# A change to a kernel

A Trainium2 kernel in raw Bass. Each change is traced through the code before it is run; then its result is given, and at the end why.

## The inputs

From the reference program:

~~~python
D_MODEL = 1024
BATCH = 1
SEQ = 256
DEPTH = 2
PL_DIM = 256
N_EVEN = (DEPTH + 1) // 2
N_ODD = DEPTH // 2
CONV_A_WIDTH = D_MODEL
CONV_A_KERNEL = 3
GDN_HEADS = 8
GDN_HEAD_DIM = 128
GDN_WIDTH = GDN_HEADS * GDN_HEAD_DIM
GDN_CONV_KERNEL = 4
GDN_CHUNK = 64
HGRN_HEAD_DIM = 128
HGRN_WIDTH = 2 * D_MODEL
HGRN_HEADS = HGRN_WIDTH // HGRN_HEAD_DIM
HGRN_CHUNK = 32
EVEN_IN = 4 * CONV_A_WIDTH + 4 * GDN_WIDTH + 2 * GDN_HEADS
EVEN_MIX = CONV_A_WIDTH + GDN_WIDTH
ODD_IN = 4 * HGRN_WIDTH
ODD_MIX = HGRN_WIDTH
DEEPNORM_ALPHA = (2.0 * DEPTH) ** 0.25
DEEPNORM_BETA = (8.0 * DEPTH) ** -0.25
NORM_EPS = 1e-5
DEPTH_2 = 1
N_MIXERS = 3
RMS_EPS = 1e-6
BLOCK = 128
NEG = -1e30
SWA_HEAD_DIM = 64
SWA_HEADS = D_MODEL // SWA_HEAD_DIM
SWA_KV_HEADS = SWA_HEADS // 8
SWA_GROUP = SWA_HEADS // SWA_KV_HEADS
WINDOW = 128
SB_HEAD_DIM = 64
SB_HEADS = D_MODEL // SB_HEAD_DIM
RET_QK_DIM = 256
RET_HEADS = D_MODEL // RET_QK_DIM
RET_V_DIM = 2 * RET_QK_DIM
D_FF = 4 * D_MODEL
def setup_inputs(seed=0):
    out = dict(first_inputs(seed))
    for name, value in second_inputs(seed + 1).items():
        if name != "x":
            out[name + "_2"] = value
    return out
def setup_inputs(seed=0):
    import zlib
    import numpy as np
    out = dict(_drawn_inputs(seed))
    spreads = {}
    factors = {'gdn_norm_g': 8.0,
     'lower_bounds': 8.0,
     'hgrn_norm_g': 8.0,
     'attn_norm_2': 6.432,
     'mlp_norm_2': 9.416,
     'final_norm_2': 8.113,
     'swa_sinks_2': 8.0}
    for name, (base, spread) in spreads.items():
        noise = np.random.default_rng([zlib.crc32(name.encode()), seed]).standard_normal(out[name].shape)
        drawn = base * np.exp(spread * noise) if base else spread * noise
        out[name] = __import__('jax').numpy.asarray(drawn.astype(out[name].dtype))
    for name, factor in factors.items():
        out[name] = (out[name] * factor).astype(out[name].dtype)
    return out
~~~

## The kernel

This version passes the check below. Parts that the changes do not touch are left out, as marked.

~~~python
from contextlib import ExitStack
import concourse.bass as bass
from concourse import mybir
F32 = mybir.dt.float32
F32R = mybir.dt.float32r
I32 = mybir.dt.int32
ALU = mybir.AluOpType
ACT = mybir.ActivationFunctionType
AX_X = mybir.AxisListType.X
P = 128
T = 256
NT = T // P
# ... lines 13 to 29 left out
LEVELS = [1, 2, 4, 8, 16, 32, 64]
# ... lines 31 to 35 left out
TABLE = TAIL + KT * 16
C_ID, C_UPTO, C_AFTER, C_ONES = 0, P, 2 * P, 3 * P
C_NEG = 4 * P
# ... lines 39 to 58 left out
def load_list():
# ... lines 60 to 64 left out
    out = [(name, pair, 0, 0) for pair in range(GH // 2) for name in GD_PARTS]
    out += chunks("hcbz", 0, KT) + out_projection("out_even")
    out += [("pl", 0, 0, 0)] + chunks("gate", 0, 2)
    out += [(name, pair, 0, 0) for pair in range(HH // 2) for name in HG_PARTS] + out_projection("out_odd")
# ... lines 69 to 113 left out
def pe_step(half, s, g):
    return half * len(PE_STEPS) + PE_STEPS.index((s, g)) + 1
def dve_step(half, s, g):
    return half * len(DVE_STEPS) + DVE_STEPS.index((s, g)) + 1
# ... lines 118 to 121 left out
def build(nc, a, units, x_turned, p_turned, table, consts, out):
    with ExitStack() as ctx:
        def sem(name):
            return ctx.enter_context(nc.semaphore(name))
        def sb(name, shape, dt=F32, stack=ctx):
            return stack.enter_context(nc.sbuf_tensor(name, shape, dt))
# ... lines 128 to 131 left out
        columns = sb("columns", [P, TABLE])
        colA = columns[:, 0:STACK_A]
        colB = columns[:, STACK_A:STACK_A + STACK_B]
        gate_rows = columns[:, GATE_ROWS:GATE_ROWS + 2 * GH].rearrange("p (r h) -> p r h", r=2)
        sink_row = columns[:, SINKS:SINKS + AH]
        tail_w = columns[:, TAIL:TABLE].rearrange("p (k c) -> p k c", k=KT)
# ... lines 138 to 143 left out
        ctx.enter_context(nc.sbuf_tensor("quarter_ahead", [P, (192 - used) % 256 // 4], F32))
# ... lines 145 to 147 left out
        ctx.enter_context(nc.sbuf_tensor("in_step", [P, 8], F32))
# ... lines 149 to 159 left out
        ident = con[:, C_ID:C_ID + P]
        upto = con[:, C_UPTO:C_UPTO + P]
        after = con[:, C_AFTER:C_AFTER + P]
        ones = con[:, C_ONES:C_ONES + P]
        neg = {s: con[:, C_NEG + i * 64:C_NEG + (i + 1) * 64] for i, s in enumerate(LEVELS[:6])}
# ... lines 165 to 169 left out
        with ExitStack() as ph:
# ... lines 171 to 180 left out
            EL = sb("EL", [P, 2, 4 * P], stack=ph)
            AT = sb("AT", [P, 2, 4 * P], stack=ph)
            LT = sb("LT", [P, 2, 4 * P], stack=ph)
            XN = sb("XN", [P, 2, 4 * P], stack=ph)
# ... lines 185 to 225 left out
        low_banks = ctx.enter_context(nc.psum_tensor("bank01", [P, 1024], F32))
        SB = [low_banks[:, 0:512], low_banks[:, 512:1024]]
        high_banks = ctx.enter_context(nc.psum_tensor("bank23", [P, 1024], F32))
        SB += [high_banks[:, 0:512], high_banks[:, 512:1024]]
# ... lines 230 to 278 left out
        gdn_products = sem("gdn_products")
        gdn_vector = sem("gdn_vector")
        gdn_exp = sem("gdn_exp")
        gdn_squares = sem("gdn_squares")
        gdn_level = sem("gdn_level")
# ... lines 284 to 352 left out
        vec_chain, act_chain = sem("vec_chain"), sem("act_chain")
# ... lines 354 to 363 left out
        block = ctx.enter_context(nc.Block())
        @block.sync
        def _(sp):
# ... lines 367 to 371 left out
            for u in range(1, SPLITS):
# ... lines 373 to 380 left out
                if u == 2:
                    sp.dma_start(columns[:, :], table).then_inc(columns_loaded, 16)
# ... lines 383 to 392 left out
        @block.gpsimd
# ... lines 394 to 423 left out
        @block.tensor
        def _(pe):
            at = {"unit": 0}
# ... lines 427 to 434 left out
            def unit_ready(u=None):
                if u is None:
                    u = at["unit"]
                    at["unit"] += 1
# ... lines 439 to 473 left out
            def part_transposes(layer, c, t, signal):
                bank = pair_of(OUT[layer], c)[t]
                for j in range(4):
                    k = 4 * c + j
                    last = pe.transpose(bank[:, j * P:(j + 1) * P], xtok[:, t, k * P:(k + 1) * P], ident)
# ... lines 479 to 486 left out
            def layer_tail(layer):
                first = at["unit"] - SKEW
                at["unit"] = FIRST_SPLIT[("gate", 2 * layer, 0)] + 8
                for t in range(NT):
                    for n in range(SKEW, 16):
# ... lines 492 to 497 left out
                        elif q == 3:
# ... lines 499 to 511 left out
                for c in range(2):
                    for t in range(NT):
                        for q in range(4):
# ... lines 515 to 518 left out
                            elif q == 3:
# ... lines 520 to 527 left out
                                x2_transposes(layer, 1, 0)
            def tail():
                pe.wait_ge(tail_low, 1)
                for k in range(KT):
                    last = three(SB[1][0:16, 0:T], (tail_hi[:, k, :], tail_lo[:, k, :]), (x_hi[:, k, :], x_lo[:, k, :]),
                                 start=(k == 0), stop=(k == KT - 1))
                last.then_inc(tail_out, 1)
            def tail_turn():
                pe.wait_ge(tail_rows, 1)
                for t in range(NT):
                    last = pe.transpose(SB[1][:, T + 16 * t:T + 16 * t + 16], hs[0:16, t * P:(t + 1) * P], ident[0:16, 0:16])
                last.then_inc(tail_turned, 1)
            def wide_unit(half, bank, xh, xl, tokens_out=False, u=None):
                if u is None:
                    u = at["unit"]
                    at["unit"] += 1
                if u == 0:
                    pe.wait_ge(early_low, 1)
                else:
                    pe.wait_ge(lo_done, u + 1)
                wh, wl = [w[:, u % NSPL, :].rearrange("p (k c) -> p k c", k=4) for w in (whi, wlo)]
                for kk in range(4):
                    k = 4 * half + kk
                    if u == 0 and kk == 2:
                        pe.wait_ge(lo_done, 1)
                        pe.wait_ge(x_ready, 2)
                    elif u < EARLY and kk == 2:
                        pe.wait_ge(early_low, u + 1)
                    for j in range(2):
                        cols = slice(j * P, (j + 1) * P)
                        if tokens_out:
                            ops = (xh[:, k, cols], xl[:, k, cols]), (wh[:, kk, :], wl[:, kk, :])
                        else:
                            ops = (wh[:, kk, cols], wl[:, kk, cols]), (xh[:, k, :], xl[:, k, :])
                        last = three(bank[:, j * T:(j + 1) * T], *ops, start=(k == 0 and j == 0), stop=(k == KT - 1))
                return last
            def gd_dense(n):
                m = SWAPPED.get(n, n)
                p, part, half = m // 8, GD_PARTS[m // 2 % 4], m % 2
                group = "gd_kq" if part in ("gd_k", "gd_q") else "gd_vz"
                if n % 4 == 0:
                    group_start(group, p)
                if n < 4:
                    pe.wait_ge(x_ready, 1 if n == 0 else 2 * half + 2)
                wide_unit(half, pair_of(group, p)[1 if part in ("gd_q", "gd_z") else 0], x_hi, x_lo).then_inc(split_used, 1)
            def k_sums_of(p):
                if p == 0:
                    pe.wait_ge(rest_loaded, 16)
                pe.wait_ge(k_squares, p + 1)
                bank = pair_of("gd_kq", p)[0]
                for i in range(2):
                    for t in range(NT):
                        last = pe.matmul(bank[:, 2 * i + t:2 * i + t + 1], cv[:, 0, i * T + t * P:i * T + (t + 1) * P], ones[:, 0:1],
                                         start=True, stop=True)
                last.then_inc(k_sums, 1)
            def gate_sums_of():
                pe.wait_ge(gates_ready, 1)
                pe.matmul(SB[3][:, 0:GH], after, gt[:, 5, 0, :], start=True, stop=True)
                pe.matmul(SB[3][:, GH:2 * GH], upto, gt[:, 5, 1, :], start=True, stop=True).then_inc(gate_sums, 1)
            def unit(g_buf, u):
                return g_buf[:, u * P:(u + 1) * P]
            def block(g_buf, u, b, first=0):
# ... lines 590 to 595 stand in the diff
                        continue
                    A, B = SB[2 * g], SB[2 * g + 1]
                    tok = slice(g * P, (g + 1) * P)
                    heads = [4 * half + u for u in range(4)]
                    if s == 0:
                        pe.wait_ge(gdn_gates, half + 1)
                        if half == 0:
                            pe.wait_ge(gate_exp, 1)
                        else:
                            pe.wait_ge(gdn_vector, dve_step(0, 20, g))
                    elif s == 1:
                        pe.wait_ge(conv_silu, 3 * (2 * half + 1) + 2)
                        pe.wait_ge(gdn_vector, dve_step(half, 0, g))
                    elif s == 3:
                        pe.wait_ge(conv_silu, 3 * (2 * half + 2))
                        pe.wait_ge(gdn_vector, dve_step(half, 2, g))
                    elif s < 17:
                        pe.wait_ge(gdn_vector, dve_step(half, s - 1, g))
                    elif s == 17:
                        pe.wait_ge(gdn_vector, dve_step(half, 16, 0))
                    elif s == 18:
                        pe.wait_ge(gdn_vector, dve_step(half, 17, 0))
                    elif s == 19:
                        pe.wait_ge(gdn_vector, dve_step(half, 18, 1))
                    else:
                        pe.wait_ge(gdn_both, 2 * half + g + 1)
                    for u, h in enumerate(heads):
                        o = slice(u * P, (u + 1) * P)
                        if s == 0:
                            pe.matmul(A[:, o], upto, unit(GAF[:, g, :], u), start=True, stop=True)
                            last = pe.matmul(B[:, o], unit(GAF[:, g, :], u), upto, start=True, stop=True)
                        elif s == 1:
                            pe.matmul(A[:, o], kT[:, h, tok], kT[:, h, tok], start=True, stop=True)
                            last = pe.matmul(B[:, o], kT[:, h, tok], qT[:, h, tok], start=True, stop=True)
                        elif s == 2:
                            last = pe.transpose(A[:, o], unit(EL[:, g, :], u), ident)
                            if g == 1:
                                last = pe.matmul(B[:, o], gt[:, 5, 1, h:h + 1].broadcast_to([P, P]), upto, start=True, stop=True)
                        elif s == 3:
                            pe.transpose(A[:, o], kT[:, h, tok], ident)
                            last = pe.transpose(B[:, o], vT[:, h, tok], ident)
                        elif s == 14:
# ... lines 638 to 651 stand in the diff
                            last = pe.matmul(A[:, o], unit(KX[:, 1, :], u), unit(XT[:, 1, :], u), start=True, stop=True)
                        elif s == 17:
                            last = pe.matmul(B[:, o], unit(KX[:, 0, :], u), unit(XN[:, 0, :], u), start=True, stop=True)
                        elif s == 18:
                            pe.matmul(A[:, o], unit(XT[:, 1, :], u), unit(VB[:, 1, :], u), start=True, stop=False)
# ... lines 657 to 663 stand in the diff
                        for j in range(2):
                            u = 2 * g + j
                            pe.matmul(A[:, j * T:j * T + P], unit(XN[:, 0, :], u), unit(AT[:, 0, :], u), start=True, stop=True)
                            pe.matmul(A[:, j * T + P:(j + 1) * T], unit(LT[:, 0, :], u), unit(QD, u), start=True, stop=False)
                            last = pe.matmul(A[:, j * T + P:(j + 1) * T], unit(XN[:, 1, :], u), unit(AT[:, 1, :], u), start=False, stop=True)
                    if s == 20:
                        last = pe.matmul(B[:, :], ones, EL[:, g, :], start=True, stop=True)
                    last.then_inc(gdn_products, 1)
            def out_unit(name, n):
                g = n // 8
                c, q = (n // 4 % 2, n % 4) if g == 0 else (n // 2 % 2, n % 2 + 2 * (n // 4 % 2))
                if g == 0 and q == 0:
                    group_start(name, c)
                xh, xl = ((ya_hi, ya_lo), (yb_hi, yb_lo))[g]
                if name == "out_even":
                    pe.wait_ge(ya_ready if g == 0 else gdn_ready, 2 * q + 2 if g == 0 else q + 1)
                else:
                    pe.wait_ge(hg_ready, 4 * g + q + 1)
                token_unit(name, c, q, xh, xl, g == 0 and q == 0, g == 1 and q == 3).then_inc(split_used, 1)
            for n in range(GD_STEPS):
                if n < FIRST_YA:
                    gd_dense(n)
                elif n < FIRST_OUT:
                    dense_feature("hcbz", (n - FIRST_YA) // 4, n % 4, x_hi, x_lo)
                else:
                    out_unit("out_even", n - FIRST_OUT)
                if n == 8:
                    tail()
                if n == 11:
                    tail_turn()
                if n == 14:
                    gate_sums_of()
                if n < FIRST_YA and n % 8 == 5:
                    k_sums_of(n // 8)
                if n in GDN_AT:
                    gdn(*GDN_AT[n])
            layer_tail(0)
            def tokens_of(buf, par, i, t):
                return buf[:, par, i * T + t * P:i * T + (t + 1) * P]
            def hg_dense(g):
                p, part, half = g // 8, HG_PARTS[g // 2 % 4], g % 2
                group = "qf" if part in ("hg_f", "hg_q") else "vz"
                if g % 4 == 0:
                    group_start(group, p)
                if g < 4:
                    pe.wait_ge(x2_ready, 2 * half + 2)
                at["unit"] += 1
                last = wide_unit(half, pair_of(group, p)[1 if part in ("hg_f", "hg_z") else 0], x_hi, x_lo, part == "hg_v",
                                 u=FIRST_SPLIT[("hg_f", 0, 0)] + g)
                if g == 1:
                    last.then_inc(split_used, 2)
                elif g != 2:
                    last.then_inc(split_used, 1)
            def hg_diagonal(p):
                pe.wait_ge(hg_q, p + 1)
                if p > 0:
                    pe.wait_ge(hg_picked, 5 * p)
                    pe.wait_ge(hg_cross, p)
                for u in range(4):
                    for b in range(2):
                        rows = slice(64 * b, 64 * b + 64)
                        last = pe.matmul(SB[1][rows, u * 64:(u + 1) * 64], tokens_of(hk, p % 2, u // 2, u % 2)[:, rows],
                                         tokens_of(q0, p % 2, u // 2, u % 2)[:, rows], start=True, stop=True)
# ... lines 727 to 754 left out
            def hg_out(p):
# ... lines 756 to 760 left out
                for i in range(2):
                    v0, v1 = unit(vtok[:, par, :], i), unit(vtok[:, par, :], 2 + i)
                    pe.matmul(SB[3][:, i * T:i * T + P], v0, unit(AA[:, par, :], 2 * i), start=True, stop=True)
                    pe.matmul(SB[3][:, i * T + P:(i + 1) * T], v0, unit(CR[:, par, :], i), start=True, stop=False)
                    last = pe.matmul(SB[3][:, i * T + P:(i + 1) * T], v1, unit(AA[:, par, :], 2 * i + 1), start=False, stop=True)
# ... lines 766 to 792 left out
            def root_row():
                for i in range(NT):
                    last = pe.matmul(SB[0][:, i * P:(i + 1) * P], mv[:, i, 2:3].broadcast_to([P, P]), ident, start=True, stop=True)
# ... lines 796 to 829 left out
            def mlp_transposes(c, t):
                pe.wait_ge(r_done, 2 * c + t + 1)
                bank = pair_of("o_att", c)[t]
                for j in range(4):
                    k = 4 * c + j
                    last = pe.transpose(bank[:, j * P:(j + 1) * P], xtok[:, t, k * P:(k + 1) * P], ident)
# ... lines 836 to 839 left out
            for t in range(11):
# ... lines 841 to 854 left out
                if 2 <= t < 10:
# ... lines 856 to 859 left out
                    for j in range(6):
                        b = high_banks[:, j * P:(j + 1) * P]
                        head, block_ = (j // 2, j % 2) if j < 4 else (j - 4, 2)
                        last = pe.transpose(b, score_block(r, head, block_), ident)
# ... lines 864 to 877 left out
            first = at["unit"]
            at["unit"] += 4
            for t, c, q in ((0, 0, 2), (1, 0, 2), (0, 0, 3), (1, 0, 3), (0, 1, 2), (0, 1, 3), (1, 1, 2), (1, 1, 3)):
# ... lines 881 to 884 left out
                elif q == 3:
# ... lines 886 to 920 left out
            first = at["unit"]
            for t in range(NT):
                for n in range(32 - DOWN_SKEW, 32):
# ... lines 924 to 939 left out
                    elif t == 1:
                        last.then_inc(split_used, 1)
        @block.scalar
        def _(act):
            raised = {}
            at = {"unit": 0}
            def link(ins, sem_=act_chain):
                ins.then_inc(sem_, 1)
                settle(sem_)
# ... lines 949 to 955 left out
            def split_until(end):
                while at["unit"] < min(end, SPLITS):
                    u = at["unit"]
# ... lines 959 to 964 left out
                    at["unit"] += 1
# ... lines 966 to 1048 left out
            def gdn(half, s):
                for g in range(2):
                    A, B = SB[2 * g], SB[2 * g + 1]
                    if s == 0:
                        act.wait_ge(gdn_products, pe_step(half, 0, g))
                        link(act.activation(A[:, :], A[:, :], ACT.Exp))
                        act.activation(B[:, :], B[:, :], ACT.Exp).then_inc(gdn_exp, 1)
                        settle(gdn_exp)
                    if s == 2 and g == 1:
                        act.wait_ge(gdn_products, pe_step(half, 2, 1))
                        act.activation(B[:, :], B[:, :], ACT.Exp).then_inc(gdn_exp, 1)
                        settle(gdn_exp)
                    if s == 18:
                        act.wait_ge(gdn_vector, dve_step(half, 17, 0))
                        hh = 4 * half + 2 * g
                        link(act.activation(B[:, :].rearrange("p (h t) -> p h t", h=2), qT[:, hh:hh + 2, :], ACT.Square,
                                            scale=(EPS * P * Q_SPREAD) ** 0.5))
                    if s == 19:
                        act.wait_ge(gdn_products, pe_step(half, 19, g))
                        act.activation(EL[:, g, :], A[:, :], ACT.Square).then_inc(gdn_squares, 1)
                        settle(gdn_squares)
                    if s == 20:
                        act.wait_ge(gdn_products, pe_step(half, 20, g))
                        link(act.activation(B[:, :], B[:, :], ACT.Ln, scale=1.0 / P, bias=EPS * Q_SPREAD * 1e-6))
                        act.activation(B[:, :], B[:, :], ACT.Exp, scale=-0.5).then_inc(gdn_rstd, 1)
                        settle(gdn_rstd)
                if s == 20:
                    for g in range(2):
                        act.wait_ge(gdn_vector, dve_step(half, 20, g))
# ... lines 1078 to 1362 left out
        @block.vector
        def _(vec):
            raised = {}
            def link(ins, sem_=vec_chain):
                ins.then_inc(sem_, 1)
                settle(sem_)
# ... lines 1369 to 1397 left out
            x_low(3)
            low_beside(2)
            vec.wait_ge(columns_loaded, 16)
            def gates():
                vec.wait_ge(tail_copied, 1)
                link(vec.tensor_tensor(gt[:, 1, :, :], gt[:, 1, :, :], gate_rows[:, 1, :].unsqueeze(1).broadcast_to([P, NT, GH]), ALU.add))
                link(vec.tensor_scalar(gt[:, 4, :, :], gt[:, 1, :, :], -1.0, None, ALU.mult))
                vec.tensor_tensor(gt[:, 4, :, :], gt[:, 4, :, :], gt[:, 1, :, :], ALU.min).then_inc(gates_abs, 1)
                settle(gates_abs)
                vec.wait_ge(gates_tanh, 1)
                link(vec.tensor_scalar(gt[:, 2, :, :], gt[:, 2, :, :], 1.0, 0.5, ALU.add, ALU.mult))
                vec.wait_ge(gates_log, 1)
                link(vec.scalar_tensor_tensor(gt[:, 5, :, :], gt[:, 1, :, :], 0.0, gt[:, 4, :, :], ALU.max, ALU.add))
                vec.scalar_tensor_tensor(gt[:, 5, :, :], gt[:, 5, :, :], -1.0,
                    gate_rows[:, 0, :].unsqueeze(1).broadcast_to([P, NT, GH]), ALU.mult, ALU.mult).then_inc(gates_ready, 1)
                settle(gates_ready)
            def heads(g, row, half):
                return gt[:, row, g, 4 * half:4 * half + 4].unsqueeze(2).broadcast_to([P, 4, P])
            def four(ap):
                return ap.rearrange("p (u c) -> p u c", u=4)
            def all4(m):
                return m.unsqueeze(1).broadcast_to([P, 4, P])
            def gate_products(half):
                for g in range(2):
                    link(vec.tensor_tensor(four(GAF[:, g, :]), all4(after), heads(g, 5, half), ALU.mult), gdn_gates if g else vec_chain)
            def bound_parts():
                l0, l1 = colB[:, LB:LB + HH], colB[:, LB + HH:LB + 2 * HH]
                link(vec.tensor_tensor(lbc[:, 2, :], l0, l1, ALU.max))
                link(vec.tensor_tensor(lbc[:, 0, :], l0, lbc[:, 2, :], ALU.subtract))
                vec.tensor_tensor(lbc[:, 1, :], l1, lbc[:, 2, :], ALU.subtract).then_inc(lb_diff, 1)
                settle(lb_diff)
            def bounds():
                vec.wait_ge(lb_exp, 1)
                link(vec.tensor_tensor(lbc[:, 2, :], lbc[:, 0, :], lbc[:, 1, :], ALU.add))
                link(vec.reciprocal(lbc[:, 3, :], lbc[:, 2, :]))
                link(vec.tensor_tensor(lbc[:, 3, :], lbc[:, 3, :], lbc[:, 1, :], ALU.mult))
                link(vec.tensor_scalar(lbc[:, 4, :], lbc[:, 3, :], 0.5, 0.5, ALU.mult, ALU.add))
                link(vec.tensor_scalar(lbc[:, 5, :], lbc[:, 3, :], -0.5, 0.5, ALU.mult, ALU.add))
                vec.tensor_scalar(lbc[:, 6, :], lbc[:, 5, :], -1.0, None, ALU.mult).then_inc(lb_done, 1)
                settle(lb_done)
            def conv(p, part, i):
                si, b = {"k": (0, 0), "q": (1, 1), "v": (2, 0)}[part]
                n = 2 * (3 * p + si) + i
                vec.wait_ge(conv_tap, 2 * (3 * p + si) + 2)
                bank = pair_of("gd_vz" if part == "v" else "gd_kq", p)[b]
                for back in range(1, 4):
                    w = (3 - back) * 24 + GD_COLUMNS["gd_" + part] * GH + 2 * p + i
                    o = cv[:, si, i * T + back:(i + 1) * T]
                    link(vec.scalar_tensor_tensor(o, bank[:, i * T:(i + 1) * T - back], colA[:, w:w + 1], o, ALU.mult, ALU.add),
                         conv_done if back == 3 else vec_chain)
            def take_k_sums(p):
                vec.wait_ge(k_sums, p + 1)
                link(vec.tensor_copy(kn[:, 0, :, 2 * p:2 * p + 2].rearrange("p t h -> p h t"),
                    pair_of("gd_kq", p)[0][:, 0:4].rearrange("p (h t) -> p h t", h=2)), k_taken)
                free("gd_kq", p)
            def gate_factors(half):
                hh = slice(4 * half, 4 * half + 4)
                vec.wait_ge(k_norms, half + 1)
                link(vec.tensor_tensor(gt[:, 3, :, hh], gt[:, 2, :, hh], kn[:, 2, :, hh], ALU.mult))
                link(vec.tensor_tensor(gt[:, 8, :, hh], gt[:, 2, :, hh], kn[:, 3, :, hh], ALU.mult))
                link(vec.tensor_tensor(gt[:, 7, 1, hh], gt[:, 6, 1, hh], gt[:, 8, 1, hh], ALU.mult))
            def all64(m, rows=slice(0, P)):
                return m[rows].unsqueeze(1).broadcast_to([rows.stop - rows.start, 4, 64])
            def blocks(ap, first=0):
                return ap[:, first:first + 256].rearrange("p (u c) -> p u c", u=4)
            def columns(ap, s, which):
                return ap.rearrange("p (n t r) -> p n t r", t=2, r=s)[:, :, which, :]
            def gdn(half, s):
                for g in range(2):
                    if (s, g) not in DVE_STEPS:
                        continue
                    if 6 <= s < 16 and s % 2 == 0:
                        vec.wait_ge(gdn_level, 10 * half + s - 6 + g + 1)
                    else:
                        vec.wait_ge(gdn_products, pe_step(half, s, g))
                    A, B = SB[2 * g], SB[2 * g + 1]
                    if s == 0:
                        vec.wait_ge(gdn_exp, 3 * half + g + 1)
                        link(vec.tensor_tensor(four(EL[:, g, :]), four(A[:, :]), heads(g, 8, half), ALU.mult))
                        vec.tensor_tensor(four(AT[:, g, :]), four(B[:, :]), all4(upto), ALU.mult).then_inc(gdn_vector, 1)
                        settle(gdn_vector)
                    elif s == 1:
                        link(vec.tensor_tensor(EL[:, g, :], A[:, :], EL[:, g, :], ALU.mult))
                        vec.tensor_tensor(AT[:, g, :], B[:, :], AT[:, g, :], ALU.mult).then_inc(gdn_vector, 1)
                        settle(gdn_vector)
                    elif s == 2:
                        if g == 1:
                            vec.wait_ge(gdn_exp, 3 * half + 3)
                            link(vec.tensor_tensor(four(QD), qT[:, 4 * half:4 * half + 4, P:T], four(B[:, :]), ALU.mult))
                        upper, lower = slice(0, 64), slice(64, P)
                        link(vec.tensor_copy(LT[upper, g, :].rearrange("p (h u c) -> p h u c", h=2, u=4),
                                             A[upper, :].rearrange("p (u h c) -> p h u c", u=4, h=2)))
                        vec.tensor_copy(blocks(LT[lower, g, :]), four(A[lower, :])[:, :, 64:P]).then_inc(gdn_vector, 1)
                        settle(gdn_vector)
                        link(vec.tensor_tensor(blocks(XN[upper, g, :]), four(EL[upper, g, :])[:, :, 0:64], all64(neg[1], upper), ALU.mult))
                        link(vec.tensor_tensor(blocks(XN[lower, g, :]), four(EL[lower, g, :])[:, :, 64:P], all64(neg[1], lower), ALU.mult))
                        link(vec.tensor_tensor(blocks(XN[:, g, :]), blocks(XN[:, g, :]), all64(ident64), ALU.add))
                        link(vec.tensor_tensor(blocks(EL[:, g, :], 256), blocks(LT[:, g, :]), all64(neg1t), ALU.mult))
                        link(vec.tensor_tensor(blocks(EL[:, g, :], 256), blocks(EL[:, g, :], 256), all64(ident64), ALU.add))
                        link(vec.memset(four(XT[lower, g, :])[:, :, 0:64], 0.0))
                    elif s == 3:
                        link(vec.tensor_tensor(four(KX[:, g, :]), four(A[:, :]), heads(g, 6 + g, half), ALU.mult))
                        vec.tensor_tensor(four(VB[:, g, :]), four(B[:, :]), heads(g, 3, half), ALU.mult).then_inc(gdn_vector, 1)
                        settle(gdn_vector)
                    elif s == 15:
                        vec.tensor_copy(four(XT[0:64, g, :])[:, :, 64:P], blocks(B[0:64, :])).then_inc(gdn_vector, 1)
                        settle(gdn_vector)
                    elif s < 16:
                        lv = LEVELS[(s - 4) // 2 + 1]
                        if s == 4:
                            vec.tensor_tensor(blocks(EL[:, g, :]), blocks(A), all64(neg[lv]), ALU.mult).then_inc(gdn_vector, 1)
                            settle(gdn_vector)
                        elif s % 2 == 0:
                            if s == 14:
                                link(vec.tensor_scalar(EL[64:P, g, 0:256], A[64:P, 0:256], -1.0, None, ALU.mult))
# ... lines 1513 to 1519 stand in the diff
                                link(vec.tensor_copy(four(XT[64:P, g, :])[:, :, 64:P], blocks(EL[64:P, g, :], 256)))
                        else:
                            o = columns(XN[:, g, 0:256], lv, 0)
                            vec.tensor_tensor(o, B[:, 0:128].rearrange("p (n r) -> p n r", r=lv), o, ALU.add).then_inc(gdn_vector, 1)
                            settle(gdn_vector)
                    elif s == 16 and g == 0:
                        vec.tensor_copy(XN[:, 0, :], A[:, :]).then_inc(gdn_vector, 1)
                        settle(gdn_vector)
                    elif s == 16:
                        vec.tensor_scalar(LT[:, 1, :], A[:, :], -1.0, None, ALU.mult).then_inc(gdn_vector, 1)
                        settle(gdn_vector)
                    elif s == 17:
                        vec.tensor_copy(LT[:, 0, :], B[:, :]).then_inc(gdn_vector, 1)
                        settle(gdn_vector)
                    elif s == 18:
                        vec.tensor_copy(XN[:, 1, :], A[:, :]).then_inc(gdn_vector, 1)
                        settle(gdn_vector)
                    elif s == 19:
                        vec.wait_ge(gdn_squares, 2 * half + g + 1)
                        link(vec.tensor_tensor(EL[:, g, :], B[:, :], EL[:, g, :], ALU.add), gdn_both)
                        vec.wait_ge(z_gain, 2 * half + g + 1)
                        hh = 4 * half + 2 * g
                        vec.scalar_tensor_tensor(o_gated[g].rearrange("p (h t) -> p h t", h=2), A[:, :].rearrange("p (h t) -> p h t", h=2),
                            colB[:, GDNG:GDNG + 1], szb[:, hh:hh + 2, :], ALU.mult, ALU.mult).then_inc(gdn_vector, 1)
                        settle(gdn_vector)
                    elif s == 20:
                        vec.wait_ge(gdn_rstd, 2 * half + g + 1)
                        vec.tensor_tensor(VB[:, g, :], B[:, :], o_gated[g], ALU.mult).then_inc(gdn_vector, 1)
                        settle(gdn_vector)
            def gdn_low(half):
                for g in range(2):
                    vec.wait_ge(gdn_hi, 2 * half + g + 1)
                    hh = 4 * half + 2 * g
                    vec.tensor_tensor(yb_lo[:, hh:hh + 2, :], VB[:, g, :].rearrange("p (h t) -> p h t", h=2),
                        yb_hi[:, hh:hh + 2, :].bitcast(F32), ALU.subtract).then_inc(gdn_ready, 1)
                    settle(gdn_ready)
            def ya(j):
                vec.wait_ge(h_copied, 2 * j + 2)
                u = pair_of("hcbz", j)[0][:, T:2 * T]
                vec.tensor_tensor(u, u, hs[:, :], ALU.mult).then_inc(ya_u, 1)
                settle(ya_u)
            def ya_conv(j):
                vec.wait_ge(ya_tap, j + 1)
                bank = pair_of("hcbz", j)
                for back in range(1, 3):
                    w = CONV_A + (2 - back) * 8 + j
                    o = yf[:, back:T]
                    link(vec.scalar_tensor_tensor(o, bank[0][:, T:2 * T - back], colB[:, w:w + 1], o, ALU.mult, ALU.add))
                link(vec.tensor_tensor(yf[:, :], bank[1][:, 0:T], yf[:, :], ALU.mult))
                vec.tensor_tensor(bank[1][:, 0:T], bank[1][:, T:2 * T], yf[:, :], ALU.mult).then_inc(ya_done, 1)
                settle(ya_done)
            def ya_low(j):
                vec.wait_ge(ya_hi_done, j + 1)
                vec.tensor_tensor(ya_lo[:, j, :], pair_of("hcbz", j)[1][:, 0:T], ya_hi[:, j, :].bitcast(F32), ALU.subtract).then_inc(ya_ready, 1)
                settle(ya_ready)
                free("hcbz", j)
            for n in range(GD_STEPS):
                if n == GDN_FIRST[0]:
                    vec.wait_ge(consts_loaded, 16)
                if n == 7:
                    vec.wait_ge(tail_split, 1)
                    vec.tensor_tensor(tail_lo[:, :, :], tail_w[:, :, :], tail_hi[:, :, :].bitcast(F32), ALU.subtract).then_inc(tail_low, 1)
                    settle(tail_low)
                if n == 14:
                    vec.wait_ge(rest_loaded, 16)
                    gate_products(0)
# ... lines 1586 to 1619 left out
            def row_stats(squares):
                for i in range(NT):
                    link(vec.bn_aggr(mv[:, i, 0:2], stats[:, i, :, :].rearrange("p c s -> p (c s)")), mean_done if i and not squares else vec_chain)
                if squares:
                    link(vec.tensor_tensor(mv[:, :, 3:4], mv[:, :, 0:1], mv[:, :, 0:1], ALU.mult))
                    vec.tensor_tensor(mv[:, :, 1:2], mv[:, :, 1:2], mv[:, :, 3:4], ALU.add).then_inc(mean_done, 1)
                    settle(mean_done)
            def out_residual(layer, t):
                if layer == 0 and t == 0:
                    vec.wait_ge(tokens_loaded, 16)
                for c in range(2):
# ... lines 1631 to 1635 left out
                    link(vec.scalar_tensor_tensor(bank[:, :], xtok[:, t, cols], ALPHA, bank[:, :], ALU.mult, ALU.add))
# ... lines 1637 to 1643 left out
            def ln_offset(layer, t):
                vec.wait_ge(ln_rstd, 2 * layer + t + 1)
                for c in range(2):
                    bank, cols = pair_of(OUT[layer], c)[t], slice(c * COLS, (c + 1) * COLS)
                    link(vec.scalar_tensor_tensor(xtok[:, t, cols], bank[:, :], mv[:, t, 2:3], gb[:, 1, cols], ALU.mult, ALU.add), ln_done)
# ... lines 1649 to 1655 left out
            def gated(layer, c, t):
# ... lines 1657 to 1660 left out
                link(vec.scalar_tensor_tensor(bank[:, :], eg[:, n % 2, :], 1.0, bank[:, :], ALU.add, ALU.mult))
                link(vec.scalar_tensor_tensor(o, bank[:, :], 0.5, o, ALU.mult, ALU.add), x2_done)
# ... lines 1663 to 1704 left out
            for n, s in enumerate(LEVELS[1:]):
                f_at[s] = sum(2 * T // x for x in LEVELS[1:1 + n])
# ... lines 1707 to 1727 left out
            def hg_diagonal(p):
# ... lines 1729 to 1731 left out
                for b in range(2):
                    rows = slice(64 * b, 64 * b + 64)
                    mask = ident[rows, rows].unsqueeze(1).broadcast_to([64, 4, 64]).bitcast(I32)
                    link(vec.copy_predicated(four(AA[rows, p % 2, :])[:, :, rows], mask, SB[1][rows, 0:256].rearrange("p (u c) -> p u c", u=4)),
                         hg_picked if b else vec_chain)
            def hg_blocks(p, n):
# ... lines 1738 to 1758 left out
                for b in range(2):
                    rows, cols = slice(64 * b, 64 * b + 64), slice(96 * b, 96 * b + 96)
                    a = four(AA[rows, par, :])[:, :, rows].rearrange("p u (m c) -> p u m c", c=4 * s)
                    got = four(SB[0][rows, :])[:, :, 0:96].rearrange("p u (m c) -> p u m c", c=6 * s)
                    mask = pick[s][rows, cols].rearrange("p (m c) -> p m c", c=6 * s).unsqueeze(1).broadcast_to([64, 4, 16 // s, 6 * s])
                    link(vec.copy_predicated(a[:, :, :, s:4 * s], mask[:, :, :, 0:3 * s], got[:, :, :, 0:3 * s]))
                    link(vec.copy_predicated(a[:, :, :, 2 * s:4 * s], mask[:, :, :, 3 * s:5 * s], got[:, :, :, 3 * s:5 * s]))
                    link(vec.copy_predicated(a[:, :, :, 3 * s:4 * s], mask[:, :, :, 5 * s:6 * s], got[:, :, :, 5 * s:6 * s]),
                         hg_picked if b else vec_chain)
# ... lines 1768 to 1824 left out
            def queries(quarter):
# ... lines 1826 to 1828 left out
                for j in range(2):
                    t = 2 * quarter + j
                    link(vec.scalar_tensor_tensor(qa[:, t, :], bank[:, j * T:(j + 1) * T], AD ** -0.5 * 2.0 ** t, root[:, :], ALU.mult, ALU.mult),
                         att_in if j else vec_chain)
# ... lines 1833 to 1853 left out
            def scores(t):
# ... lines 1855 to 1860 left out
                for j in range(2):
                    slope = 2.0 ** (-8.0 * (2 * t + j + 1) / AH)
                    row = (t % 3) * 2 * LG + j * LG
                    for tile, first, n in ((0, 0, 2), (1, 2, 1)):
# ... lines 1865 to 1867 left out
                        last = vec.tensor_tensor_reduce(o, dist[:, cols].rearrange("p (b c) -> p b c", b=n),
                                                        bank[j][:, cols].rearrange("p (b c) -> p b c", b=n), slope, sink, ALU.add, ALU.min,
                                                        accum_out=st_att[:, par, 0, 2 * tile + j:2 * tile + j + 1])
                        link(last, att_neg if (j, tile) == (1, 1) else vec_chain)
# ... lines 1872 to 1874 left out
            def probs_turned(t):
# ... lines 1876 to 1878 left out
                vec.tensor_copy(pt[:, t % 2, :], high_banks[:, 0:6 * P]).then_inc(att_pt, 1)
# ... lines 1880 to 1897 left out
            def o_residual(c, t):
# ... lines 1899 to 1903 left out
                vec.tensor_tensor(o, o, pair_of("o_att", c)[t][:, :], ALU.add).then_inc(r_done, 1)
# ... lines 1905 to 1950 left out
            def end_square(i, parts):
                link(vec.bn_aggr(mv[:, i, 0:2], parts.rearrange("p c s -> p (c s)")))
                vec.scalar_tensor_tensor(mv[:, i, 1:2], mv[:, i, 0:1], mv[:, i, 0:1], mv[:, i, 1:2], ALU.mult, ALU.add).then_inc(mean_done, 1)
                settle(mean_done)
            for c in range(2):
                vec.wait_ge(down_part, c + 1)
                o = xtok[:, 0, c * COLS:(c + 1) * COLS]
                link(vec.tensor_tensor(o, o, pair_of("down", c)[0][:, :], ALU.add))
# ... lines 1959 to 1968 left out
            link(vec.tensor_tensor(o, o, pair_of("down", 0)[1][:, :], ALU.add), end_sum)
# ... lines 1970 to 1973 left out
            link(vec.tensor_tensor(o, o, pair_of("down", 1)[1][:, :], ALU.add))
            for b in range(2):
                vec.wait_ge(down_part, 5 + b)
                cols = slice(COLS + b * T, COLS + (b + 1) * T)
                link(vec.tensor_tensor(xtok[:, 1, cols], xtok[:, 1, cols], SB[b][:, 0:T], ALU.add), end_sum)
# ... lines 1979 to 1984 left out
def shape_constants():
# ... lines 1986 to 1993 left out
    for n, s in enumerate(LEVELS[:6]):
# ... lines 1995 to 1997 left out
    for n, s in enumerate((1, 4, 16)):
        same = np.arange(P)[:, None] // (4 * s) == np.arange(P // (4 * s))[None, :]
        block = np.arange(P) // s % 4
        rows = np.stack([block == b for b in (0, 0, 0, 1, 2, 1)], 1)
        mask = (same[:, :, None] & rows[:, None, :])[:, :, :, None].repeat(s, 3)
        out[:, C_PICK + 192 * n:C_PICK + 192 * (n + 1)] = mask.reshape(P, 192)
# ... lines 2004 to 2011 left out
    name, i, g, half = entry
# ... lines 2013 to 2078 left out
~~~

## The check

Each version is built for the chip and then run in the instruction-level simulator with its race detector on. The run must end, and the outputs must be finite and agree with the reference within bounds. A version can fail by a data race, a semaphore race, a deadlock, NaN or inf, wrong values, a read of memory that it has not written, or a refusal by the build. The simulator fills memory that was never written with NaN and refuses most reads of bytes that still belong to an earlier tile. The race detector takes semaphore waits and drains, with what follows from them, as order. Queue order serves between TensorE's matmuls and transposes, except in the row-tile case below; on another engine it does not order a compute instruction's write after an earlier compute instruction's read, whatever the distance. It also counts as data races, when nothing orders them, two engines on one PSUM bank and 32-partition quadrant, reads included; two matmuls from different row tiles of one tiling mode into one bank and quadrant; and two Pool instructions in which different Q7 cores both read or both write the same 16 partitions, the cores being counted from each operand's start partition. A wait on an engine's compute instruction covers its earlier compute instructions. Most reads of SBUF or PSUM bytes last written under another tensor's name are refused, padding included.

## Change 1, to the kernel above

~~~diff
--- before.py
+++ after.py
@@ -590,6 +590,12 @@
                 return g_buf[64 * b:64 * b + 64, first + u * 64:first + (u + 1) * 64]
             def even_odd(ap, s, which):
                 return ap.rearrange("p (m t r) -> p m t r", t=2, r=s)[:, :, which, :]
+            def inverse_block(g, s, u, b, place, side):
+                A, B = SB[2 * g], SB[2 * g + 1]
+                if s % 2 == 0:
+                    return pe.matmul(block(A, place, side), block(LT[:, g, :], u, b), block(XN[:, g, :], u, b), start=True, stop=True)
+                return pe.matmul(B[64 * b:64 * b + 64, u * 32:(u + 1) * 32], block(EL[:, g, :], place, side, 256),
+                                 even_odd(block(EL[:, g, :], place, side), LEVELS[(s - 5) // 2 + 1], 0), start=True, stop=True)
             def gdn(half, s):
                 for g in range(2):
                     if (s, g) not in PE_STEPS:
@@ -638,14 +644,12 @@
                             last = pe.matmul(block(A, u, 1), block(LT[:, g, :], u, 0, 256), block(XN[:, g, :], u, 0), start=True, stop=True)
                         elif s == 15:
                             last = pe.matmul(block(B, u, 0), block(EL[:, g, :], u, 1), block(EL[:, g, :], u, 1, 256), start=True, stop=True)
-                        elif s < 16 and s % 2 == 0:
+                        elif s in (4, 5):
                             for b in range(2):
-                                last = pe.matmul(block(A, u, b), block(LT[:, g, :], u, b), block(XN[:, g, :], u, b), start=True, stop=True)
-                        elif s < 15:
-                            lv = LEVELS[(s - 5) // 2 + 1]
-                            for b in range(2):
-                                last = pe.matmul(B[64 * b:64 * b + 64, u * 32:(u + 1) * 32], block(EL[:, g, :], u, b, 256),
-                                                 even_odd(block(EL[:, g, :], u, b), lv, 0), start=True, stop=True)
+                                last = inverse_block(g, s, u, b, u, b)
+                        elif s < 14:
+                            for v, b in ((2 * (u % 2), u // 2), (2 * (u % 2) + 1, 1 - u // 2)):
+                                last = inverse_block(g, s, v, b, 2 * (v // 2) + b, v % 2)
                         elif s == 16 and g == 0:
                             last = pe.matmul(A[:, o], unit(XT[:, 0, :], u), unit(VB[:, 0, :], u), start=True, stop=True)
                         elif s == 16:
@@ -657,7 +661,9 @@
                             last = pe.matmul(A[:, o], unit(LT[:, 1, :], u), unit(LT[:, 0, :], u), start=False, stop=True)
                     if 6 <= s < 16 and s % 2 == 0:
                         last.then_inc(gdn_level, 1)
-                        for u in range(4):
+                        for u in range(2) if s < 14 else ():
+                            last = pe.transpose(unit(B, u), unit(XN[:, g, :], u), ident)
+                        for u in range(4) if s == 14 else ():
                             for b in range(2):
                                 last = pe.matmul(block(B, u, b), block(XN[:, g, :], u, b), ident64[64 * b:64 * b + 64, :], start=True, stop=True)
                     if s == 19:
@@ -1513,7 +1519,10 @@
                             else:
                                 link(vec.tensor_tensor(blocks(EL[:, g, :]), blocks(A), all64(neg[lv]), ALU.mult))
                             vec.wait_ge(gdn_products, pe_step(half, s, g))
-                            vec.tensor_copy(columns(EL[:, g, 256:512], lv // 2, 1), columns(B[:, 0:256], lv // 2, 1)).then_inc(gdn_vector, 1)
+                            if s in (6, 14):
+                                vec.tensor_copy(EL[:, g, 256:512], B[:, 0:256]).then_inc(gdn_vector, 1)
+                            else:
+                                vec.tensor_copy(columns(EL[:, g, 256:512], lv // 2, 1), columns(B[:, 0:256], lv // 2, 1)).then_inc(gdn_vector, 1)
                             settle(gdn_vector)
                             if s == 14:
                                 link(vec.tensor_copy(four(XT[0:64, g, :])[:, :, 0:64], blocks(EL[0:64, g, :], 256)))
~~~

### Trace

1. Hunks in order.
 - Hunk 1 adds `inverse_block(g, s, u, b, place, side)`. Even `s` writes bank `A = SB[2 * g]` at rows 64·side from `LT` and `XN` rows 64·b. Odd `s` writes bank `B` at rows 64·b from `EL` rows 64·side.
 - Hunk 2 keeps steps 4 and 5 at `place, side = u, b`. Steps 6 to 13 get a new (v, b) order and place (2·(v//2)+b, v%2).
 - Hunk 3 replaces the eight 64-row products after `gdn_level` by two full transposes of `XN` units into `B` for s in 6, 8, 10, 12. Step 14 keeps the old form.
 - Hunk 4 makes VectorE copy all of `B[:, 0:256]` into `EL[:, g, 256:512]` at s = 6 and 14.

2. Is the transposed layout consistent? `pe.transpose(unit(B, u), unit(XN[:, g, :], u), ident)` turns columns 128u to 128u+127. Block (v, b) lies at rows 64b, columns 64v, that is unit v//2, column half v%2. After the turn it lies at rows 64·(v%2), columns 128·(v//2)+64·b. That is block place 2·(v//2)+b, side v%2, exactly the arguments passed. For v=3, b=0: unit 1, rows 64 to 127, columns 128 to 191, place 2, side 1. The layout agrees.

3. Does the even product land in the same place? For s=6 the call writes `block(A, place, side)`. VectorE then forms `blocks(EL[:, g, :])` from `blocks(A)` times `all64(neg[lv])`, keeping positions. The odd step reads `block(EL, place, side, 256)` and `block(EL, place, side)`, both at rows 64·side, and writes `B[64b:64b+64, 32v:32v+32]`. That is the original position, where VectorE adds it to `XN`. The values agree if `neg[lv]` is alike in both 64-row halves; its construction is left out.

4. Are all eight blocks covered? u=0 gives (0,0),(1,1); u=1 gives (2,0),(3,1); u=2 gives (0,1),(1,0); u=3 gives (2,1),(3,0). Each appears once, and places with sides are also distinct.

5. Levels in `inverse_block`: s=5 gives `LEVELS[1]` = 2, s=7 gives `LEVELS[2]` = 4, s=13 gives `LEVELS[5]` = 32. These equal the removed `lv`.

6. Is any old-layout content left in `EL[256:512]`? At step 2 it is written in the plain layout, and step 5 still reads the plain layout. Step 6 copies all 256 columns of `B`, so it moves wholly to the new layout. At s=8 only the odd columns of width 4 are copied (lv=8, lv//2=4). The pattern has period 8, which divides 64, so it fits any block place. At s=14 the old products refill `B` in plain layout and the copy is full, so step 15's `block(EL[:, g, :], u, 1, 256)` finds what it expects. The two transposes write all of `B[:, 0:256]`, so no unwritten byte is read.

7. Operands: transposes are 128 by 128 fp32 with `ident`, output in PSUM, 128 columns each. The products have lhsT and rhs on the same 64 partitions, M=64, N=64 or 32. Output starts at 0 or 64. All are legal in form. The full copy reads PSUM on VectorE into SBUF with fp32, which is also legal.

8. Waits across engines. PE for s in 4..16 waits on `dve_step(half, s - 1, g)`, unchanged. `last.then_inc(gdn_level, 1)` hangs on the last A product, then `last.then_inc(gdn_products, 1)` on the second transpose. Counts are one each as before, so no wait changes value. While VectorE reads `A`, the transposes write `B`, another bank. That closes the cross-engine side.

9. Is TensorE alone in order? The Trainium skill's page on TensorE says the row tile comes from where lhsT and rhs start in SBUF and the column tile from where the output starts in PSUM. For even s the row tile is 64·b and the column tile is 64·side, with bank `A` for every call.
 - u=0: (v,b)=(0,0): row tile 0, output rows 0 to 63. (1,1): row tile 64, output rows 64 to 127.
 - u=1: (2,0) and (3,1): the same two pairings.
 - u=2: (0,1): row tile 64, output rows 0 to 63. (1,0): row tile 0, output rows 64 to 127.
 - u=3: (2,1) and (3,0): as u=2.

10. So at s=6, g=0, the product at u=1 from row tile 0 and the product at u=2 from row tile 64 both write bank `SB[0]`, quadrants 0 and 1. Their columns differ (place 2 against place 1), but the skill's PSUM page states that different row tiles cannot access one bank at once and that software must synchronise them, with a collision counted per bank and quadrant rather than per address.

11. Is there an order between them? Within the `for u` loop there is only `last = inverse_block(...)`: no wait and no semaphore increment. The waits stand before the loop, and `gdn_level` is signalled after it. The pages say matmuls start and complete in program order, yet the row-tile exception to this is explicit for one bank, and the check gives queue order no force between two matmuls from different row tiles of one tiling mode into one bank and quadrant. Grouping the straight pairings before the crossed ones does not separate them. The conflict stands.

12. How did the removed lines avoid it? They wrote `block(A, u, b)` from rows 64b, so row tile 0 met only quadrants 0 and 1, and row tile 64 only 2 and 3. The odd step did likewise in `B`. Step 14's A products all use row tile 0, and step 15 only row tile 64. The new code breaks this separation.

13. The odd steps have the same fault: at s=7, (1,1) reads rows 64 and writes `B` rows 64 to 127; (0,1) at u=2 reads rows 0 (side 0) and writes `B` rows 64 to 127. Steps 4 and 5 keep row and column tile equal and are clean.

14. Weighing: the layout algebra, semaphore counts and initialisation hold, so wrong values, a hang and unwritten reads are not indicated. The unordered row-tile writes into one bank and quadrant occur in program text on every schedule, first at s=6 of half 0. The forecast is a data race reported there, before any output comparison.

Verdict before the run: it fails with a data race (chance of passing: 8 in 100).

### Result

The version failed with a data race.

~~~text
PsumBankConflict: PSUM bank conflict (core 0): PE WRITE(bank01) and the earlier PE WRITE(bank01) both use PSUM bank 4, partitions 0-31, and nothing orders them: the earlier instruction is PE instruction #759 and engine PE is only synchronized with PE instructions through #724. PSUM collision: two Tensor Engine matmuls from different row tiles (stationary operands at SBUF partitions 0 and 64, tiling mode 64x64) write the same PSUM bank quadrant (partitions 0-63 and 0-63) without ordering. The PE array runs different row tiles of one tiling mode concurrently; on trn2 this is NRT error 1004 (PSUM_COLLISION) at 4 or more fp32 columns per matmul and silently wrong sums at 1-2 columns.
Prior Instruction I-2431 :  PE Matmult out=[dt.float32@bank01_set+128:[[1024, 64], [1, 64]]] in=[dt.float32@XN_set+128:[[1024, 64], [1, 64]], dt.float32@LT_set+128:[[1024, 64], [1, 64]]] start_tensor_calc=True stop_tensor_calc=True tile_size=(64, 64) tile_position=(0, 0) 
Current Instruction I-2433 :  PE Matmult out=[dt.float32@bank01_set+64:[[1024, 64], [1, 64]]] in=[dt.float32@XN_set+65536:[[1024, 64], [1, 64]], dt.float32@LT_set+65536:[[1024, 64], [1, 64]]] start_tensor_calc=True stop_tensor_calc=True tile_size=(64, 64) tile_position=(64, 0) 
~~~

## Trying a fix

Steps 9 to 11 found it: #759, row tile 0, is the u=1 product (2, 0) at `bank01` column 128. I-2433, row tile 64, is the u=2 product (0, 1) at column 64. Step 13 covers bank `B`. A PE completion wait between u=1 and u=2 must order both banks.

~~~diff
--- before.py
+++ after.py
@@ -282,4 +282,5 @@
         gdn_squares = sem("gdn_squares")
         gdn_level = sem("gdn_level")
+        gdn_straight = sem("gdn_straight")
         gdn_both = sem("gdn_both")
         gdn_rstd = sem("gdn_rstd")
@@ -649,4 +650,8 @@
                                 last = inverse_block(g, s, u, b, u, b)
                         elif s < 14:
+                            if u == 2:
+                                at["straight"] = at.get("straight", 0) + 1
+                                last.then_inc(gdn_straight, 1)
+                                pe.wait_ge(gdn_straight, at["straight"])
                             for v, b in ((2 * (u % 2), u // 2), (2 * (u % 2) + 1, 1 - u // 2)):
                                 last = inverse_block(g, s, v, b, 2 * (v // 2) + b, v % 2)
~~~

The wait makes every straight product finish before a crossed one starts, in even and odd steps alike. Within each group one row tile keeps to one output half, and later steps already wait through VectorE. The counter rises once per wait, so no deadlock is expected. Remaining risks are the unprinted semaphore total and the masks behind `neg[lv]`, which must match in both 64-row halves. A pass is likely. Chance of passing: 86 in 100.

The patched version passed the check.

The run confirms that the added wait leaves no conflict for the check to report and that the values and waits agree; the patched version was not run on a chip. The patch cures the fault. The wait for odd steps was not tested alone, since the first message concerned an even step. No other printed place needs mending.

## Why change 1 failed

The rule comes from the Trainium skill's page on PSUM: TensorE writes from different row tiles of one tiling mode into one bank and quadrant need a synchronisation that the queue does not give. Before the change, `block(A, u, b)` was written from rows 64·b, so each row tile kept its own quadrants. The fault is real on a chip too: the page measures error 1004 at 4 or more fp32 columns per matmul, and the two reported products write 64 each.

The trace in hindsight. The forecast was right, by the true cause. Steps 10 and 11 decided it, and both hold. Step 13's further conflict at odd `s` follows from the code but was not shown by a run, as the check stopped earlier; the patched version orders those products too. Step 3 rested on the left-out construction of `neg[lv]`. The failing run left that open; the patched version keeps the same layout and masks, and its values agreed.

To carry over. When a change remaps which rows a small matmul reads or which it writes, list row tile, bank and output quadrant for every call in the loop, and look for two row tiles of one tiling mode meeting in one bank and quadrant with no completion wait or drain between, even where columns differ.
